# Two-layer conditioned network: mLSTM, gated convolution and MLPs, prompt and samples

A Trainium2 kernel in raw Bass, and a series of changes to it. Each change is traced through the code, then its result is given.

The kernel streams weight columns as numbered tiles of 128 columns through four `raw` slots. The sync engine fetches them, the scalar engine copies the high part to `wh`, GpSimd (for the even tiles before `T_QK` the vector engine) subtracts to get the low part `wl`, and the tensor engine sums three partial products per unit tile into a two-bank slot of `G`. Sixteen-tile groups mix eight unit tiles, which multiply the activations, with four pairs of `ada_w` tiles, which multiply the conditioning vectors into `B4`; the table `MIXED` gives that order to the sync, scalar and tensor engines. The scalar engine evacuates each result and the vector engine drains it. Counting semaphores (`s_raw`, `s_hi`, `s_lo`, `s_used`, `s_ev`, `s_dr`, `s_ae`, `s_at`) order the engines by tile, group or pair number, with a per-pass step inside `Fori` loops.

## The inputs

The reference program's inputs, by name, type and shape:

~~~text
x_prompt: float32 [1, 512, 1024]
x_sample: float32 [8, 4, 1024]
c_prompt: float32 [1, 1024]
c_sample: float32 [8, 1024]
state_mlstm_C: float32 [1, 8, 8, 64, 128]
state_mlstm_n: float32 [1, 8, 8, 64]
state_mlstm_m: float32 [1, 8, 8]
state_conv: float32 [1, 8, 2, 1024]
ada_w: float32 [2, 1024, 6144]
ada_b: float32 [2, 6144]
norm_g: float32 [2, 2, 1024]
final_norm_g: float32 [1024]
mlstm_w_in: float32 [1, 1024, 3088]
mlstm_b_gates: float32 [1, 16]
mlstm_head_g: float32 [1, 1024]
mlstm_w_out: float32 [1, 1024, 1024]
conv_w_in: float32 [1, 1024, 3072]
conv_w: float32 [1, 3, 1024]
conv_w_out: float32 [1, 1024, 1024]
mlp_w_up: float32 [2, 1024, 4096]
mlp_w_down: float32 [2, 4096, 1024]
~~~

## The kernel

This version passes the check below. Parts that the changes do not touch are left out, as marked.

~~~python
import concourse.bass as bass
from concourse import mybir
from contextlib import ExitStack
F32 = mybir.dt.float32
F32R = mybir.dt.float32r
ALU = mybir.AluOpType
ACT = mybir.ActivationFunctionType
AX = mybir.AxisListType
P = 128
D = 1024
KT = D // P
SEQ, SB, ST = 512, 8, 4
PH, SH = SEQ // 2, SB * ST // 2
HALF = PH + SH
TOK = 2 * HALF
NS = SB * ST
NSEQ = 1 + SB
H, DK, DV = 8, 64, 128
DVA = DV + 1
NJ = SEQ // P
EPS = 1e-6
SLOTS, LEAD = 4, 3
NMOD = 6
DFF = 4 * D
QUARTERS = DFF // D
CONVW = 3
UROW = 2 + SEQ + SB * (2 + ST)
LAST_COL = HALF + PH - 1
T_ADA0, T_ADA1 = 0, 8
T_QK, T_V, T_O, T_WOUT = 16, 32, 48, 64
T_MLP0, T_MLP0_LAST = 80, 176
T_CG, T_XT, T_BG, T_COUT = 192, 200, 208, 216
T_MLP1, T_MLP1_LAST, T_END = 224, 272, 288
G_QK, G_V, G_O, G_WOUT, G_MLP0, G_MLP0_LAST = 0, 8, 16, 24, 32, 80
G_CG, G_XT, G_BG, G_COUT, G_MLP1, G_MLP1_LAST = 96, 104, 112, 120, 128, 176
MIXED = ((0, 0), (1, 1), (2, None, 0), (4, 2), (5, 3), (6, None, 1), (8, 4), (9, 5), (10, None, 2),
         (12, 6), (13, None, 3), (15, 7))
X_AFTER = {1: (0, 1), 2: (2, 3), 3: (4, 5), 4: (6, 7)}
X_NORM0, X_Y, X_NORM1, X_NORM2, X_NORM3 = 0, 8, 16, 24, 32
class Count:
    def __init__(self, engine, sem):
        self.engine, self.sem, self.n = engine, sem, 0
    def link(self, ins):
        ins.then_inc(self.sem, 1)
        self.n += 1
        self.engine.wait_ge(self.sem, self.n)
def halves(ap):
    return ap.rearrange("p (h c) -> p h c", h=2)
def prompt(ap):
    return halves(ap)[:, :, 0:PH]
def sample(ap):
    return halves(ap)[:, :, PH:HALF]
def sample4(ap):
    return sample(ap).rearrange("p h (b t) -> p h b t", t=ST)
def col(t):
    return (t // PH) * HALF + t % PH
def build_program(nc, ins, outs):
    ctx = ExitStack()
    with ctx:
        base = (nc.sbuf_base + 63) // 64 * 64
        mark = {"at": base}
        def sb(name, shape, dt=F32, at=None):
            n = 4
            for s in shape[1:]:
                n *= s
            n = (n + 31) // 32 * 32
            if at is None:
                at = mark["at"]
                mark["at"] += n
            return nc.alloc_sbuf_tensor_at(name, shape, dt, offset=at)
        def region(nbytes):
            at = mark["at"]
            mark["at"] += (nbytes + 31) // 32 * 32
            return at
        def sem(name):
            return ctx.enter_context(nc.semaphore(name))
        ROW = TOK * 4
        at_x = region(KT * ROW)
        xT = sb("xT", [P, KT, TOK], at=at_x)
        NUMB = 2080
        PW = sum(SEQ - P * j for j in range(NJ))
# ... lines 82 to 157 left out
        parrow0 = sb("parrow0", [P, P], at=at_f + 12288)
        parrow1 = sb("parrow1", [40, P], at=at_f + 12288 + 512)
        ccol = sb("ccol", [P, KT, NSEQ], at=at_f + 12288 + 1024)
        cexp = sb("cexp", [P, KT, NSEQ], at=at_f + 12288 + 1024 + 512)
        u = sb("u", [P, KT, UROW], at=at_f)
        yc = sb("yc", [P, KT, TOK], at=at_f + KT * UROW * 4)
        crows = sb("crows", [2 * SB, D], at=at_f + KT * UROW * 4 + KT * ROW)
        urows = sb("urows", [2 * NSEQ, D], at=at_f + KT * UROW * 4 + KT * ROW)
        ulast = sb("ulast", [P, KT, 2 * NSEQ], at=at_f + KT * UROW * 4 + KT * ROW + D * 4)
        assert mark["at"] <= nc.sbuf_usable_end, mark["at"] - nc.sbuf_usable_end
        G = ctx.enter_context(nc.psum_tensor("G", [P, 4, 512], F32))
        B = ctx.enter_context(nc.psum_tensor("B", [P, 4, 512], F32))
        B4, B5, B7, B6 = [B[:, i, :] for i in range(4)]
        rstd = B[:, 1:3, 0:HALF]
        SUMS = 500
        def slot(g):
            return G[:, 2 * (g % 2):2 * (g % 2) + 2, 0:HALF]
        xspill = nc.dram_tensor("xspill", [P, KT * TOK], F32, kind="Internal").ap()
        bounce = nc.dram_tensor("bounce", [5, H, NS], F32, kind="Internal").ap()
        s_raw = [sem(f"raw_in{i}") for i in range(SLOTS)]
        s_hi = sem("hi_ready")
        s_lo = [sem("lo_even"), sem("lo_odd")]
        s_used = sem("tile_used")
        s_ev = sem("evacuated")
        s_dr = sem("drained")
        s_mid = sem("drain_mid")
        s_ae = sem("ada_pair_out")
        s_at = sem("ada_cols")
        s_tr = sem("ada_turned")
        s_cmb = sem("ada_mid")
# ... lines 188 to 226 left out
        def at(n, j, per):
            return n if j is None else j * per + n
        def split_wait(eng, t, j, per):
            eng.wait_ge(s_hi, at(t + 1, j, per))
            eng.wait_ge(s_lo[t % 2], at(t // 2 + 1, j, per // 2))
        @block.sync
        def _(sp):
            def fetch(t, w, c, j=None, per=0):
                if t >= SLOTS:
                    sp.wait_ge(s_lo[t % 2], at((t - SLOTS) // 2 + 1, j, per // 2))
                nc.sync.dma_start(raw[:, t % SLOTS], w.rearrange("(k p) n -> p k n", p=P)[:, :, bass.ds(c, P)])\
                    .then_inc(s_raw[t % SLOTS], 16)
            def unit(t0, w, c0, j=None, per=0):
                for m in range(KT):
                    fetch(t0 + m, w, c0 + P * m, j, per)
            def mixed(t0, w, c0, wa, ca, j=None, per=0):
                mixed_part(MIXED, t0, w, c0, wa, ca, j, per)
            def mixed_part(order, t0, w, c0, wa, ca, j=None, per=0):
                for o, m, *pair in order:
                    if m is not None:
                        fetch(t0 + o, w, c0 + P * m, j, per)
                    else:
                        for i in range(2):
                            fetch(t0 + o + i, wa, ca + P * (2 * pair[0] + i), j, per)
            ada = [ins["ada_w"][layer] for layer in range(2)]
            w_in, w_out = ins["mlstm_w_in"][0], ins["mlstm_w_out"][0]
            nc.sync.dma_start(crow[0:1, :], ins["c_prompt"]).then_inc(s_cin, 16)
            nc.sync.dma_start(crow[1:NSEQ, :], ins["c_sample"]).then_inc(s_cin, 16)
            unit(T_ADA0, ada[0], 0)
            unit(T_ADA1, ada[0], D)
            mixed(T_QK, w_in, 0, ada[0], 2 * D)
            sp.wait_ge(s_kx, X_NORM0 + KT)
            for h2 in range(2):
                for b in range(SB):
                    nc.sync.dma_start(C0[DK * h2:DK * (h2 + 1), b, :, 0:DV],
                                      ins["state_mlstm_C"][0, b].rearrange("(a h) d e -> h d a e", h=2)[h2]).then_inc(s_sin, 16)
                nc.sync.dma_start(C0[DK * h2:DK * (h2 + 1), :, :, DV:DVA].rearrange("p b a o -> p (b a) o"),
                                  ins["state_mlstm_n"][0].rearrange("b (a h) d -> h d (b a)", h=2)[h2]
                                  .rearrange("d (b o) -> d b o", o=1)).then_inc(s_sin, 16)
            mixed(T_V, w_in, D, ada[0], 3 * D)
            mixed(T_O, w_in, 2 * D, ada[0], 4 * D)
            mixed_part(MIXED[:3], T_WOUT, w_out, 0, ada[0], 5 * D)
            sp.wait_ge(s_cud, 1)
            for h2 in range(2):
                for b in range(SB):
                    nc.sync.dma_start(outs[6][0, b].rearrange("(a h) d e -> h d a e", h=2)[h2],
                                      C0[DK * h2:DK * (h2 + 1), b, :, 0:DV]).then_inc(s_out, 16)
                nc.sync.dma_start(outs[7][0].rearrange("b (a h) d -> h d (b a)", h=2)[h2].rearrange("d (b o) -> d b o", o=1),
                                  C0[DK * h2:DK * (h2 + 1), :, :, DV:DVA].rearrange("p b a o -> p (b a) o")).then_inc(s_out, 16)
            sp.wait_ge(s_y, H)
            sp.wait_ge(s_num, H)
            for k in range(KT):
                nc.sync.dma_start(xT[:, k, :], xspill[:, k * TOK:(k + 1) * TOK]).then_inc(s_back, 16)
            mixed_part(MIXED[3:], T_WOUT, w_out, 0, ada[0], 5 * D)
            up, down = ins["mlp_w_up"], ins["mlp_w_down"]
            def down_rows(layer, quarter):
                return down[layer, bass.ds(quarter * D, D), :]
            with sp.Fori(0, QUARTERS - 1) as j:
                mixed(T_MLP0, up[0], j * D + D, ada[1], j * D, j, 32)
                mixed(T_MLP0 + 16, down_rows(0, j + 1), 0, ada[1], j * D + 3 * D, j, 32)
            unit(T_MLP0_LAST, up[0], 0)
            unit(T_MLP0_LAST + 8, down_rows(0, 0), 0)
            cw = ins["conv_w_in"][0]
            unit(T_CG, cw, D)
            unit(T_XT, cw, 2 * D)
            unit(T_BG, cw, 0)
            unit(T_COUT, ins["conv_w_out"][0], 0)
            with sp.Fori(0, QUARTERS - 1) as j:
                unit(T_MLP1, up[1], j * D + D, j, 16)
                unit(T_MLP1 + 8, down_rows(1, j + 1), 0, j, 16)
# ... lines 297 to 305 left out
        def _(act):
            chain = Count(act, s_a)
            def hi(t, j=None, per=0):
                if t >= T_END:
                    return
                act.wait_ge(s_raw[t % SLOTS], at(16 * (t // SLOTS + 1), j, per // SLOTS * 16))
                if t >= SLOTS:
                    act.wait_ge(s_used, at(t - SLOTS + 1, j, per))
                nc.scalar.activation(wh[:, t % SLOTS], raw[:, t % SLOTS], ACT.Copy).then_inc(s_hi, 1)
            def to_stage(func, free=None, **kw):
                def evac(t, g, j, per_t, per_g):
                    act.wait_ge(s_used, at(t + 1, j, per_t))
                    if g >= 2:
                        act.wait_ge(s_dr, at(g - 1, j, per_g))
                    nc.scalar.activation(halves(stage[g % 2][:, :]), slot(g), func, **kw).then_inc(s_ev, 1)
                return evac
            def to_v(t, g, j, per_t, per_g):
                act.wait_ge(s_used, t + 1)
                act.wait_ge(s_dr, g - 1)
                nc.scalar.activation(vs[g % 2][:, :].rearrange("p (h c) -> p h c", h=2), slot(g)[:, :, PH:HALF], ACT.Copy)
                nc.scalar.activation(halves(stage[g % 2][:, :]), slot(g), ACT.Copy).then_inc(s_ev, 1)
            def to_qk(t, g, j, per_t, per_g):
                m = g - G_QK
                act.wait_ge(s_used, t + 1)
                dst = qT if m < 4 else kT
                nc.scalar.activation(halves(dst[:, m % 4, :]), slot(g), ACT.Copy).then_inc(s_ev, 1)
            def to_u(t, g, j, per_t, per_g):
                m = g - G_CG
                act.wait_ge(s_used, t + 1)
                ps = slot(g)
                nc.scalar.activation(u[:, m, 2:2 + SEQ].rearrange("p (h c) -> p h c", h=2),
                                     ps[:, :, 0:PH], ACT.Copy)
                nc.scalar.activation(
                    u[:, m, 2 + SEQ:UROW].rearrange("p (h b t) -> p h b t", h=2, t=2 + ST)[:, :, :, 2:2 + ST],
                    ps[:, :, PH:HALF].rearrange("p h (b t) -> p h b t", t=ST), ACT.Copy).then_inc(s_ev, 1)
            def ada_pair(t, pair, k, j=None, per_t=0, per_k=0):
                act.wait_ge(s_used, at(t + 2, j, per_t))
                if k >= 4:
                    act.wait_ge(s_tr, at(k // 4, j, per_k // 4))
                nc.scalar.activation(modrow[:, 2 * P * pair:2 * P * (pair + 1)], B4[0:2 * NSEQ, 0:2 * P], ACT.Copy)\
                    .then_inc(s_ae, 1)
            def ada_cols(n, j=None, per=0):
                act.wait_ge(s_tr, at(n + 1, j, per))
                if n >= 1:
                    act.wait_ge(s_cmb, at(n, j, per))
                nc.scalar.activation(modps[:, :, :], B6[:, 0:KT * 2 * NSEQ].rearrange("p (k c) -> p k c", k=KT),
                                     ACT.Copy).then_inc(s_at, 1)
            def unit(t0, g0, evac, j=None, per_t=0, per_g=0):
                for m in range(KT):
                    hi(t0 + m + LEAD, j, per_t)
                    evac(t0 + m, g0 + m, j, per_t, per_g)
            def mixed(t0, g0, n, evac, j=None, per_t=0, per_g=0, per_n=0, after={}):
                for o, m, *pair in MIXED:
                    t = t0 + o
                    if t != T_QK:
                        hi(t + LEAD, j, per_t)
                    if m is None:
                        hi(t + 1 + LEAD, j, per_t)
                        ada_pair(t, pair[0], 4 * n + pair[0], j, per_t, 4 * per_n)
                        continue
                    evac(t, g0 + m, j, per_t, per_g)
                    if m in after:
                        after[m]()
                ada_cols(n, j, per_n)
            def norm_hi(n, layer, which):
                def samples():
                    act.wait_ge(s_sm, n + 1)
                    nc.scalar.activation(Xh[:, :, :].rearrange("p k (h c) -> p k h c", h=2)[:, :, :, PH:HALF],
                                         samp[:, :, :].rearrange("p k (h c) -> p k h c", h=2), ACT.Copy).then_inc(s_smh, 1)
                sc, sh = layer * NMOD + 3 * which + 1, layer * NMOD + 3 * which
                if n == 0:
                    samples()
                for k in range(KT):
                    if n == 0:
                        nc.scalar.activation(prompt(Xh[:, k, :]), prompt(xn[:, k, :]), ACT.Identity,
                                             bias=modT[:, sh, k, 0:1], scale=gain[:, k, 0:1]).then_inc(s_hhi, 1)
                        continue
                    act.wait_ge(s_hh, KT * (n - 1) + k + 1)
                    nc.scalar.activation(prompt(Xh[:, k, :]), prompt(hb[k % 2][:, :]), ACT.Identity,
                                         bias=modT[:, sh, k, 0:1]).then_inc(s_hhi, 1)
                    if k == 0:
                        samples()
# ... lines 388 to 421 left out
            def rows_prompt():
                act.wait_ge(s_rv, 2)
                nc.scalar.activation(rows[5][:, :], rows[0][:, :], ACT.Exp, scale=-1.0).then_inc(s_ra, 1)
                for hf in range(2):
                    nc.scalar.activation(rows[1][:, hf * HALF:hf * HALF + PH], rows[3][:, hf * HALF:hf * HALF + PH],
                                         ACT.Exp, bias=rows[4][:, LAST_COL:LAST_COL + 1])
            def rows_sample():
                act.wait_ge(s_rv, 3)
                nc.scalar.activation(sample(rows[1][:, :]), sample(rows[1][:, :]), ACT.Exp)
                nc.scalar.activation(sample(rows[2][:, :]), sample(rows[2][:, :]), ACT.Exp).then_inc(s_ra, 1)
            def bounce_out():
                act.wait_ge(s_ra, 3)
                for i, r in enumerate((3, 1, 5, 4, 2)):
                    nc.scalar.dma_start(bounce[i].rearrange("h (a c) -> h a c", a=2), sample(rows[r][:, :])).then_inc(s_bo, 16)
                nc.scalar.dma_start(outs[4][0, 0, :].rearrange("(h o) -> h o", o=1), rows[0][:, LAST_COL:LAST_COL + 1])\
                    .then_inc(s_bo, 16)
                for hf in range(2):
                    nc.scalar.dma_start(outs[8][0, 4 * hf:4 * hf + 4].rearrange("b h -> h b"),
                                        sample4(rows[0][:, :])[:, hf, :, ST - 1]).then_inc(s_bo, 16)
            def bounce_in():
# ... lines 442 to 449 left out
                for h2 in range(2):
                    pair = bounce[2].rearrange("(a h) s -> h s a", h=2)
                    nc.scalar.dma_start(enm_s[NS * h2:NS * (h2 + 1), :], pair[h2]).then_inc(s_bi, 16)
                    pair = bounce[4:5].rearrange("o (a h) s -> h o a s", h=2)
                    nc.scalar.dma_start(einter_s[DK * h2:DK * (h2 + 1), :, :],
                                        pair[h2].broadcast_to((DK, H // 2, NS))).then_inc(s_bi, 16)
            def sample_decay():
                act.wait_ge(s_sp, 1)
                nc.scalar.activation(dec_s[:, :, :], dec_s[:, :, :], ACT.Exp).then_inc(s_sd, 1)
# ... lines 459 to 504 left out
            nc.scalar.activation(
                u[:, :, 2 + SEQ:UROW].rearrange("p k (b t) -> p k b t", t=2 + ST)[:, :, :, 0:2],
                B6[:, 0:KT * 2 * SB].rearrange("p (k b r) -> p k b r", k=KT, r=2), ACT.Copy).then_inc(s_cre, 1)
            unit(T_CG, G_CG, to_u)
            unit(T_XT, G_XT, to_stage(ACT.Copy))
# ... lines 510 to 524 left out
            for m in range(KT):
                act.wait_ge(s_ft, m + 1)
                nc.scalar.activation(yrow[:, :, m * P:m * P + P], G[:, m % 4, :].rearrange("p (j c) -> p j c", j=NJ), ACT.Copy)
                nc.scalar.activation(yrow_s[:, :, m * P:m * P + P],
                                     (B4, B6)[m % 2][0:SH, 0:2 * P].rearrange("p (j c) -> p j c", j=2), ACT.Copy).then_inc(s_fo, 1)
        @block.gpsimd
        def _(pool):
            chain = Count(pool, s_p)
            def lo(t, j=None, per=0):
                if t >= T_END:
                    return
                pool.wait_ge(s_hi, at(t + 1, j, per))
                nc.gpsimd.tensor_tensor(wl[:, t % SLOTS], raw[:, t % SLOTS], wh[:, t % SLOTS].bitcast(F32),
                                        ALU.subtract).then_inc(s_lo[t % 2], 1)
            def lows(t0, t1, j=None, per=0):
                for t in range(t0, t1):
                    lo(t, j, per)
            def norm_power(n):
                pool.wait_ge(s_stat, n + 1)
                nc.gpsimd.tensor_tensor(rms[:, 1, :], rms[:, 0, :], mhalf[:, :], ALU.pow).then_inc(s_rms, 1)
# ... lines 545 to 625 left out
        def _(dve):
            chain = Count(dve, s_v)
            V = nc.vector
            mids = {"n": 0}
            def mid(ins_, j=None, per=0):
                ins_.then_inc(s_mid, 1)
                mids["n"] += 1
                dve.wait_ge(s_mid, at(mids["n"], j, per))
            def drain_square(hi_out, lo_out, other):
                def drain(m, g, j, per):
                    dve.wait_ge(s_ev, at(g + 1, j, per))
                    dve.wait_ge(s_dr, at(g, j, per))
                    s = stage[g % 2][:, :]
                    o = s if other is None else other[:, m, :]
                    V.tensor_tensor(hi_out[:, m, :], s, o, ALU.mult)
                    mid(V.tensor_tensor(sqb[:, :], s, o, ALU.mult), j, per)
                    V.tensor_tensor(lo_out[:, m, :], sqb[:, :], hi_out[:, m, :].bitcast(F32), ALU.subtract)\
                        .then_inc(s_dr, 1)
                return drain
# ... lines 645 to 662 left out
            def squares(m, n):
                if m == 0:
                    if n >= 1:
                        dve.wait_ge(s_kx, (X_NORM0, X_NORM1, X_NORM2, X_NORM3)[n - 1] + KT)
                    chain.link(V.tensor_tensor(acc[:, :], xT[:, m, :], xT[:, m, :], ALU.mult))
                else:
                    chain.link(V.tensor_tensor(sqb[:, :], xT[:, m, :], xT[:, m, :], ALU.mult))
                    ins_ = V.tensor_tensor(acc[:, :], acc[:, :], sqb[:, :], ALU.add)
                    if m == KT - 1:
                        ins_.then_inc(s_acc, 1)
                    else:
                        chain.link(ins_)
            def unit(g0, drain, j=None, per=0):
                for m in range(KT):
                    drain(m, g0 + m, j, per)
            def combine(n, dst, bias_col, j=None, per=0):
                dve.wait_ge(s_at, at(n + 1, j, per))
                if n >= 1:
                    dve.wait_ge(s_mod, at(n, j, per))
                V.tensor_tensor(modsum[:, :, :], modps[:, :, 0:NSEQ], modps[:, :, NSEQ:2 * NSEQ], ALU.add)\
                    .then_inc(s_cmb, 1)
                dve.wait_ge(s_cmb, at(n + 1, j, per))
                V.tensor_tensor(modT[:, dst, :, :], modsum[:, :, :],
                                par0[:, bass.ds(bias_col, KT)].unsqueeze(2).broadcast_to((P, KT, NSEQ)), ALU.add)\
                    .then_inc(s_mod, 1)
            def norm_diag(n):
                dve.wait_ge(s_sum, n + 1)
                V.tensor_scalar(rms[:, 0, :], B6[:, SUMS:SUMS + NJ + 1], 1.0 / D, EPS, ALU.mult, ALU.add).then_inc(s_stat, 1)
                dve.wait_ge(s_rms, n + 1)
                V.tensor_tensor(diag[:, :, :], ident[:, :].unsqueeze(1).broadcast_to((P, NJ + 1, P)),
                                rms[:, 1, :].unsqueeze(2).broadcast_to((P, NJ + 1, P)), ALU.mult).then_inc(s_diag, 1)
            seq_cols = lambda t: t[:, :, 1:NSEQ].unsqueeze(3).broadcast_to((P, KT, SB, ST))
            samples_of = lambda t: t[:, :, :].rearrange("p k (h c) -> p k h c", h=2)[:, :, :, PH:HALF]
            X_OF = (X_NORM0, X_NORM1, X_NORM2, X_NORM3)
            def norm_gain(n, layer, which):
                sc = layer * NMOD + 3 * which + 1
                dve.wait_ge(s_mod, (2, 5, 12, 12)[n])
                if n >= 1:
                    dve.wait_ge(s_kx, X_OF[n - 1] + KT)
                chain.link(V.tensor_scalar(gain[:, :, :], modT[:, sc, :, :], 1.0, None, ALU.add))
                gcol = 96 + (layer * 2 + which) * KT
                chain.link(V.tensor_tensor(gain[:, :, :], gain[:, :, :],
                                           par0[:, gcol:gcol + KT].unsqueeze(2).broadcast_to((P, KT, NSEQ)), ALU.mult))
            def norm_samples(n, layer, which):
                sh = layer * NMOD + 3 * which
                by_seq = samp[:, :, :].rearrange("p k (b t) -> p k b t", t=ST)
                chain.link(V.tensor_tensor(by_seq, by_seq, seq_cols(gain), ALU.mult))
                V.tensor_tensor(by_seq, by_seq, seq_cols(modT[:, sh]), ALU.add).then_inc(s_sm, 1)
            def norm_samples_lo(n):
                dve.wait_ge(s_smh, n + 1)
                V.tensor_tensor(samples_of(Xl), samp[:, :, :].rearrange("p k (h c) -> p k h c", h=2),
                                samples_of(Xh).bitcast(F32), ALU.subtract)
            def norm_apply(n, layer, which):
# ... lines 716 to 719 left out
                def scaled(k):
                    if k >= 2:
                        dve.wait_ge(s_kx, X_OF[n] + k - 1)
                    V.scalar_tensor_tensor(prompt(hb[k % 2][:, :]), prompt(xT[:, k, :]), gain[:, k, 0:1],
                                           rstd[:, :, 0:PH], ALU.mult, ALU.mult).then_inc(s_hh, 1)
                scaled(0)
                chain.link(V.tensor_tensor(samp[:, :, :].rearrange("p k (h c) -> p k h c", h=2), samples_of(xT),
# ... lines 727 to 743 left out
            for n, t0 in enumerate((T_ADA0, T_ADA1)):
                for t in range(t0, t0 + KT, 2):
# ... lines 746 to 749 left out
                    if pair == 1:
                        dve.wait_ge(s_pt, 1)
                        V.tensor_copy(par0[:, :], B7[:, 0:P])
                        V.tensor_copy(par1[:, :], B7[:, P:P + 40]).then_inc(s_ptd, 1)
                        dve.wait_ge(s_ptd, 1)
                    if pair == 2:
# ... lines 756 to 787 left out
            R = [r[:, :] for r in rows]
# ... lines 789 to 822 left out
            def turned(dst, dst_s):
                nvt["n"] += 1
                dve.wait_ge(s_vt, nvt["n"])
                V.tensor_copy(dst, B7[:, :].rearrange("p (j c) -> p j c", j=NJ))
                V.tensor_copy(dst_s, B5[0:NS, 0:P]).then_inc(s_vtd, 1)
            dve.wait_ge(s_ra, 3)
            dve.wait_ge(s_tt, 1)
            V.tensor_copy(tok[:, :, :, :], B7[:, 0:3 * NJ * H].rearrange("p (a j h) -> p a j h", a=3, j=NJ)).then_inc(s_ttd, 1)
            dve.wait_ge(s_spill, 16)
            for m in range(KT):
# ... lines 833 to 841 left out
            for m in range(KT):
                nvt["n"] += 1
                dve.wait_ge(s_vt, nvt["n"])
                V.tensor_copy(vtok[:, :, m, 0:DV], B7[:, :].rearrange("p (j c) -> p j c", j=NJ))
                V.tensor_copy(vtok_s[:, m, 0:DV], B5[0:NS, 0:P]).then_inc(s_dr, 1)
            combine(3, 3, 3 * KT)
            dve.wait_ge(s_dr, G_O)
            KS = DK ** -0.5
# ... lines 850 to 900 left out
            for a in range(H // 2):
# ... lines 902 to 905 left out
                for b in range(SB):
# ... lines 907 to 909 left out
                    for h2 in range(2):
                        pr = slice(DK * h2, DK * (h2 + 1))
                        last = V.scalar_tensor_tensor(C0[pr, b, a, :], C0[pr, b, a, :],
                                                      einter_s[pr, a, ST * b + ST - 1:ST * b + ST],
                                                      bank[pr, h2 * DVA:(h2 + 1) * DVA], ALU.mult, ALU.add)
                    last.then_inc(s_cud, 1) if n == SB * H // 2 - 1 else last.then_inc(s_kam, 1)
            dve.wait_ge(s_sht, 1)
            V.tensor_tensor(og[:, :, :].rearrange("p k (h c) -> p k h c", h=2)[:, :, :, PH:HALF],
                            og[:, :, :].rearrange("p k (h c) -> p k h c", h=2)[:, :, :, PH:HALF],
                            B6[:, 0:H * NS].rearrange("p (k h c) -> p k h c", k=H, h=2), ALU.mult).then_inc(s_sp, 1)
            for h in range(H + 2):
                if h < H:
# ... lines 922 to 996 left out
            start = mids["n"]
            with dve.Fori(0, QUARTERS - 1) as j:
                unit(G_MLP1, drain_square(Hh, Hl, None), j, 16)
                unit(G_MLP1 + 8, residual(NMOD + 5), j, 16)
# ... lines 1001 to 1004 left out
            norm_diag(4)
            dve.wait_ge(s_root, 5)
            for m in range(KT):
                if m >= 2:
                    dve.wait_ge(s_ft, m - 1)
                V.scalar_tensor_tensor(halves(hb[m % 2][:, :]), halves(xT[:, m, :]), par1[:, m:m + 1], rstd, ALU.mult, ALU.mult)\
                    .then_inc(s_fy, 1)
        @block.tensor
        def _(pe):
            mm = nc.tensor.matmul
            def turn(out, in_, n):
                return nc.tensor.transpose(out, in_, ident[0:n, 0:n])
            def tile(t, g, xh, xl, j, per_t, per_g):
                s = t % SLOTS
                split_wait(pe, t, j, per_t)
                if g >= 2:
                    pe.wait_ge(s_ev, at(g - 1, j, per_g))
                for k in range(KT):
                    first, final = k == 0, k == KT - 1
                    for w, x, st, en in ((wh, xh, first, False), (wh, xl, False, False), (wl, xh, False, final)):
                        for hf in range(2):
                            last = mm(G[:, 2 * (g % 2) + hf, 0:HALF], w[:, s, k, :], x[:, k, hf * HALF:(hf + 1) * HALF],
                                      start=st, stop=en)
                last.then_inc(s_used, 1)
            def tile_pair(t, g, xh, xl, j, per_t, per_g, ready):
                for o in range(2):
                    split_wait(pe, t + o, j, per_t)
                    if g + o >= 2:
                        pe.wait_ge(s_ev, at(g + o - 1, j, per_g))
                for k in range(KT):
                    ready(k)
                    first, final = k == 0, k == KT - 1
                    for o in range(2):
                        s, q = (t + o) % SLOTS, 2 * ((g + o) % 2)
                        for w, x, st, en in ((wh, xh, first, False), (wh, xl, False, False), (wl, xh, False, final)):
                            for hf in range(2):
                                last = mm(G[:, q + hf, 0:HALF], w[:, s, k, :], x[:, k, hf * HALF:(hf + 1) * HALF],
                                          start=st, stop=en)
                        if final:
                            last.then_inc(s_used, 1)
            def ada_pair(t, k, j=None, per_t=0, per_k=0):
                split_wait(pe, t, j, per_t)
                split_wait(pe, t + 1, j, per_t)
                if k >= 1:
                    pe.wait_ge(s_ae, at(k, j, per_k))
                s = t % SLOTS
                for kk in range(KT):
                    for w in (wh, wl):
                        last = mm(B4[0:2 * NSEQ, 0:2 * P], c2[:, kk, :], w[:, s:s + 2, kk, :],
                                  start=(kk == 0 and w is wh), stop=(kk == KT - 1 and w is wl))
                last.then_inc(s_used, 2)
            def ada_turn(n, j=None, per=0):
                if j is None:
                    pe.wait_ge(s_ae, 4 * (n + 1))
                for m in range(KT):
                    last = turn(B6[:, m * 2 * NSEQ:(m + 1) * 2 * NSEQ], modrow[:, m * P:(m + 1) * P], 2 * NSEQ)
                last.then_inc(s_tr, 1)
            def unit(t0, g0, xh, xl, j=None, per_t=0, per_g=0, ready=None):
                tile_pair(t0, g0, xh, xl, j, per_t, per_g, ready)
                for m in range(2, KT):
                    tile(t0 + m, g0 + m, xh, xl, j, per_t, per_g)
            def mixed(t0, g0, n, xh, xl, ready, j=None, per_t=0, per_g=0, per_n=0, post=None):
                for o, m, *pair in MIXED:
                    t = t0 + o
                    if m is None:
                        ada_pair(t, 4 * n + pair[0], j, per_t, 4 * per_n)
                        continue
                    if m == 0 and ready is not None:
                        tile_pair(t, g0, xh, xl, j, per_t, per_g, ready)
                    if m <= 1 and ready is not None:
                        continue
                    if j is not None and m == KT - 1:
                        pe.wait_ge(s_ae, at(4 * (n + 1), j, 4 * per_n))
                    tile(t, g0 + m, xh, xl, j, per_t, per_g)
                    if post is not None:
                        post(m)
                ada_turn(n, j, per_n)
            def stats(n):
                pe.wait_ge(s_acc, n + 1)
                pe.wait_ge(s_at, (1, 6, 12, 12, 12)[n])
                for jt, c in enumerate((*range(0, NJ * P, P), TOK - P)):
                    last = mm(B6[:, SUMS + jt:SUMS + jt + 1], acc[:, c:c + P], ones[:, 0:1], start=True, stop=True)
                last.then_inc(s_sum, 1)
            def spread(n):
                pe.wait_ge(s_diag, n + 1)
                for bank, c, jt, o, w in ((B5, 0, 0, 0, P), (B5, P, 1, 0, P), (B5, 2 * P, 2, 0, SH),
                                          (B7, 0, 2, SH, P - SH), (B7, P - SH, 3, 0, P),
                                          (B7, 2 * P - SH, 4, P - 2 * SH, 2 * SH)):
                    last = mm(bank[:, c:c + w], ones[:, :], diag[:, jt, o:o + w], start=True, stop=True)
                last.then_inc(s_root, 1)
            def x_ready(x0):
                return lambda k: pe.wait_ge(s_kx, x0 + k + 1)
            def drained(g0, j=None, per=0):
                return lambda k: pe.wait_ge(s_dr, at(g0 + k + 1, j, per))
            pe.wait_ge(s_const, 1)
            pe.wait_ge(s_cin, 32)
            for k in range(KT):
                last = turn(B5[:, k * NSEQ:(k + 1) * NSEQ], crow[:, k * P:(k + 1) * P], NSEQ)
            last.then_inc(s_ct, 1)
            pe.wait_ge(s_cs, 1)
            for n, t0 in enumerate((T_ADA0, T_ADA1)):
                for m in range(0, KT, 2):
                    pair = (t0 + m) // 2
                    ada_pair(t0 + m, pair)
                    if pair == 0:
                        pe.wait_ge(s_pin, 80)
                        turn(B7[:, 0:P], parrow0[:, :], P)
                        turn(B7[:, P:P + 40], parrow1[:, :], 40).then_inc(s_pt, 1)
                    if pair == 1:
                        pe.wait_ge(s_xin, 80)
                        for k in range(KT):
                            last = turn(B6[:, k * NS:(k + 1) * NS], xin[0:NS, NJ, k * P:(k + 1) * P], NS)
                        last.then_inc(s_xst, 1)
                    for k in X_AFTER.get(pair, ()):
                        if k >= 4:
                            pe.wait_ge(s_xe, k - 3)
                        for jt in range(NJ):
                            last = turn(G[:, k % 4, jt * P:(jt + 1) * P], xin[:, jt, k * P:(k + 1) * P], P)
                        last.then_inc(s_xt, 1)
                    if pair == 5:
                        pe.wait_ge(s_ptd, 1)
                        stats(0)
                    if pair == 6:
                        spread(0)
                if n == 0:
                    pe.wait_ge(s_xse, 1)
                ada_turn(n)
            pe.wait_ge(s_gs, 2)
            pe.wait_ge(s_xe, KT)
            for k in range(KT):
                pe.wait_ge(s_kx, X_NORM0 + k + 1)
                for w, x, st, en in ((gh, Xh, k == 0, False), (gh, Xl, False, False), (gl, Xh, False, k == KT - 1)):
                    for hf, bank in enumerate((B5, B7)):
                        last = mm(bank[0:40, 0:HALF], w[:, k, :], x[:, k, hf * HALF:(hf + 1) * HALF], start=st, stop=en)
            last.then_inc(s_gp, 1)
            def post_k(m):
                if m == 3:
                    pe.wait_ge(s_ra, 3)
                    pe.wait_ge(s_rv, 3)
                    for i, r in enumerate((3, 1, 5)):
                        for jt in range(NJ):
                            c = (i * NJ + jt) * H
                            last = turn(B7[:, c:c + H], rows[r][:, col(jt * P):col(jt * P) + P], H)
                    last.then_inc(s_tt, 1)
                if m >= 5:
# ... lines 1150 to 1153 left out
            def turned_free():
                n = nt["n"]
                if n == 0:
                    pe.wait_ge(s_ttd, 1)
                elif n <= 4:
                    pe.wait_ge(s_vtd, n)
                else:
                    pe.wait_ge(s_dr, G_V + n - 4)
                nt["n"] += 1
            def turn_k(n):
                pe.wait_ge(s_dr, G_QK + 4 + n + 1)
                turned_free()
                for jt in range(NJ):
                    turn(B7[:, jt * P:(jt + 1) * P], kT[:, n, col(jt * P):col(jt * P) + P], P)
                turn(B5[0:NS, 0:P], ks[:, n, :], P).then_inc(s_vt, 1)
            def turn_v(m):
                pe.wait_ge(s_ev, G_V + m + 1)
                turned_free()
                st_ = stage[(G_V + m) % 2]
                for jt in range(NJ):
                    turn(B7[:, jt * P:(jt + 1) * P], st_[:, col(jt * P):col(jt * P) + P], P)
                turn(B5[0:NS, 0:P], vs[(G_V + m) % 2][:, :], P).then_inc(s_vt, 1)
            def post_v(m):
                if m >= 1:
                    turn_v(m - 1)
                if m == KT - 1:
                    turn_v(m)
# ... lines 1181 to 1183 left out
            pe.wait_ge(s_dr, G_O)
            pe.wait_ge(s_at, 5)
            for h in (*range(0, H, 2), *range(1, H, 2)):
                pr = slice(DK * (h % 2), DK * (h % 2) + DK)
# ... lines 1188 to 1200 left out
            last.then_inc(s_spv, 1)
            pe.wait_ge(s_ae, 20)
            for a in range(H // 2):
                for b in range(SB):
                    n = SB * a + b
                    pe.wait_ge(s_kam, 9 * a + 1 + (b - 1 if b >= 2 else 0))
                    mm((B4, B5)[n % 2][:, 0:2 * DVA], kam[:, b, :], vtok_s[:, 2 * a:2 * a + 2, :].rearrange("p h e -> p (h e)"),
                       start=True, stop=True).then_inc(s_cu, 1)
            pe.wait_ge(s_sp, 5)
            pe.wait_ge(s_at, 5)
            for a in range(H // 2):
                last = turn(B6[:, a * 2 * NS:(a + 1) * 2 * NS], hs[0:2 * NS, a, :], 2 * NS)
# ... lines 1213 to 1216 left out
            for h in range(H + 2):
                if h < H:
                    hm, pr = h // 2, slice(DK * (h % 2), DK * (h % 2) + DK)
                    if h:
                        pe.wait_ge(s_d, NJ * h)
                    mm(B4[:, :], sel[:, h, :], negMp[:, :], start=True, stop=True).then_inc(s_bc, 1)
                    for i in range(NJ):
                        if h:
# ... lines 1225 to 1270 left out
            pe.wait_ge(s_crin, 16)
            pe.wait_ge(s_at, 12)
            for k in range(KT):
                last = turn(B6[:, k * 2 * SB:(k + 1) * 2 * SB], crows[:, k * P:(k + 1) * P], 2 * SB)
# ... lines 1275 to 1310 left out
STORES_STATE = 2 * (SB + 1) + 2
N_STORES = STORES_STATE + 2 + KT + 1
_INS = ["x_prompt", "x_sample", "c_prompt", "c_sample", "state_mlstm_C", "state_mlstm_n", "state_mlstm_m", "state_conv",
        "ada_w", "ada_b", "norm_g", "final_norm_g", "mlstm_w_in", "mlstm_b_gates", "mlstm_head_g", "mlstm_w_out",
        "conv_w_in", "conv_w", "conv_w_out", "mlp_w_up", "mlp_w_down"]
_OUTS = [(1, SEQ, D), (SB, ST, D), (1, 1, H, DK, DV), (1, 1, H, DK), (1, 1, H), (1, 1, 2, D),
         (1, SB, H, DK, DV), (1, SB, H, DK), (1, SB, H), (1, SB, 2, D)]
def kernel(**inputs):
# ... lines 1319 to 1323 left out
    for name in _INS:
        a = np.ascontiguousarray(inputs[name])
        arrays[f"in_{name}"] = a
        args[name] = nc.dram_tensor(f"in_{name}", a.shape, mybir.dt.from_np(a.dtype), kind="ExternalInput").ap()
    outs = [nc.dram_tensor(f"out_{i}", s, F32, kind="ExternalOutput").ap() for i, s in enumerate(_OUTS)]
# ... lines 1329 to 1332 left out
~~~

## The check

Each version is built for the chip and then run in the instruction-level simulator with its race detector on. The run must end, and the outputs must be finite and agree with the reference within bounds. A version can fail by a data race (a PSUM bank conflict among them), a semaphore race, a deadlock, NaN or inf, wrong values, a read of memory that it has not written, or a refusal by the build. The simulator fills memory that was never written with NaN and refuses most reads of bytes that still belong to an earlier tile.

## Change 1, to the kernel above

~~~diff
--- before.py
+++ after.py
@@ -167,8 +167,8 @@
         assert mark["at"] <= nc.sbuf_usable_end, mark["at"] - nc.sbuf_usable_end
         G = ctx.enter_context(nc.psum_tensor("G", [P, 4, 512], F32))
         B = ctx.enter_context(nc.psum_tensor("B", [P, 4, 512], F32))
-        B4, B5, B7, B6 = [B[:, i, :] for i in range(4)]
-        rstd = B[:, 1:3, 0:HALF]
+        B4, B5, B6, B7 = [B[:, i, :] for i in range(4)]
+        rstd = B[:, 1:4:2, 0:HALF]
         SUMS = 500
         def slot(g):
             return G[:, 2 * (g % 2):2 * (g % 2) + 2, 0:HALF]
~~~

The change exchanges the PSUM banks named `B6` and `B7` within `B` and redefines `rstd` with a step of two banks. Two things are to be checked: whether `rstd` covers exactly the columns of `B5` and `B7` that `spread` writes, in the same half order, and whether every other use of these banks goes through their names without relying on their position in `B`.

Under the new unpacking, indices 1 and 3 of `B` are `B5` and `B7`, and `B[:, 1:4:2, 0:HALF]` takes exactly those, in that order. `HALF` is 272. `spread` writes `B5` columns 0 to 127, 128 to 255 and 256 to 271, then `B7` columns 0 to 111, 112 to 239 and 240 to 271, so all 272 columns of each are written. `B5` receives token columns 0 to 271 and `B7` columns 272 to 543, which is the h = 0, 1 order of `halves`. The step of two banks is 1024 elements along one partition, inside the 2048-element row, so `rstd` reads what `spread` wrote.

`stats` writes and `norm_diag` reads `B6[:, SUMS...]`; `ada_turn` and `ada_cols` share `B6[:, 0:...]`; `turn_k` and `turned` share `B7` and `B5`; the pairs `(B5, B7)` and `(B4, B6)[m % 2]` choose by name. Each name is a 512-column fp32 view, one whole 2 KiB bank. Writers, readers and the waits between them move to the other bank together, and each matmul output still lies in one bank.

Verdict: it passes the check.

Result: the version passed the check.

## Change 2, to the kernel above

~~~diff
--- before.py
+++ after.py
@@ -277,7 +277,11 @@
             sp.wait_ge(s_num, H)
             for k in range(KT):
                 nc.sync.dma_start(xT[:, k, :], xspill[:, k * TOK:(k + 1) * TOK]).then_inc(s_back, 16)
-            mixed_part(MIXED[3:], T_WOUT, w_out, 0, ada[0], 5 * D)
+            for m in range(2, KT, 2):
+                for i in range(2):
+                    fetch(T_WOUT + 2 * m + i, ada[0], 5 * D + P * (m + i))
+                for i in range(2):
+                    fetch(T_WOUT + 2 * m + 2 + i, w_out, P * (m + i))
             up, down = ins["mlp_w_up"], ins["mlp_w_down"]
             def down_rows(layer, quarter):
                 return down[layer, bass.ds(quarter * D, D), :]
~~~

The change replaces the second `mixed_part` call for `T_WOUT` on the sync engine with explicit fetches that alternate two `ada[0]` tiles and two `w_out` tiles. Two things are to be checked: whether tiles `T_WOUT + 4` to `T_WOUT + 15` are each fetched once in ascending order, and whether each holds the weights that `tile` and `ada_pair` expect at that number.

With `T_WOUT` = 64, the loop m = 2, 4, 6 fetches tiles 68 to 71, 72 to 75 and 76 to 79. Each is fetched once and in ascending order, following 64 to 67 from `MIXED[:3]`. The slots `t % SLOTS` and the `s_raw` counts therefore advance correctly, and every wait downstream is met.

`MIXED[3:]`, which the scalar and tensor engines' `mixed` still walk, makes 68 and 69 unit tiles m = 2, 3; 70 and 71 pair 1; 72 and 73 m = 4, 5; 74 and 75 pair 2; 76 m = 6; 77 and 78 pair 3; 79 m = 7. The loads put `ada[0]` blocks in 68, 69, 72, 73, 76 and 77, and `w_out` blocks in 70, 71, 74, 75, 78 and 79. Tile 77 gets ada block 7 where pair 3 wants block 6; only 79 holds what is expected.

`tile` thus multiplies activations by ada weights for output features 256 to 895, and `ada_pair` fills `modrow` columns 256 to 1023 with wrong products. The residual stream and the last modulation row of layer 0 are wrong.

Verdict: it gives wrong values.

Result: the version gave wrong values.

~~~text
output 0 (1, 512, 1024): relative error 1.167e+00 (under 2e-2 is asked for); farthest at (0, 169, 474): -17.812456130981445 for 16.094823837280273
output 1 (8, 4, 1024): relative error 1.114e+00 (under 2e-2 is asked for); farthest at (1, 3, 362): 10.717121124267578 for -15.971187591552734
output 2 (1, 1, 8, 64, 128): relative error 2.754e-06 (under 2e-2 is asked for); farthest at (0, 0, 0, 42, 121): 4.11272668838501 for 4.112715721130371
output 3 (1, 1, 8, 64): relative error 2.297e-06 (under 2e-2 is asked for); farthest at (0, 0, 6, 31): 1.2322490215301514 for 1.2322551012039185
output 4 (1, 1, 8): relative error 2.671e-06 (under 2e-2 is asked for); farthest at (0, 0, 1): 2.6592636108398438 for 2.6592485904693604
[cut]
~~~

## Change 3, to the kernel above

~~~diff
--- before.py
+++ after.py
@@ -1064,24 +1064,29 @@
                 for m in range(2, KT):
                     tile(t0 + m, g0 + m, xh, xl, j, per_t, per_g)
             def mixed(t0, g0, n, xh, xl, ready, j=None, per_t=0, per_g=0, per_n=0, post=None):
-                for o, m, *pair in MIXED:
-                    t = t0 + o
-                    if m is None:
-                        ada_pair(t, 4 * n + pair[0], j, per_t, 4 * per_n)
+                if j is None and ready is None and post is None:
+                    with pe.Fori(0, 2) as i:
+                        for m in range(0, SLOTS, 2):
+                            ada_pair(t0 + 2 * m, 4 * n + m // 2, i, 2 * SLOTS, 2)
+                            for o in range(2):
+                                tile(t0 + 2 * m + 2 + o, g0 + m + o, xh, xl, i, 2 * SLOTS, SLOTS)
+                    ada_turn(n)
+                    return
+                for m in range(0, KT, 2):
+                    t = t0 + 2 * m
+                    ada_pair(t, 4 * n + m // 2, j, per_t, 4 * per_n)
+                    if m == 0 and ready is not None:
+                        tile_pair(t + 2, g0, xh, xl, j, per_t, per_g, ready)
                         continue
-                    if m == 0 and ready is not None:
-                        tile_pair(t, g0, xh, xl, j, per_t, per_g, ready)
-                    if m <= 1 and ready is not None:
-                        continue
-                    if j is not None and m == KT - 1:
-                        pe.wait_ge(s_ae, at(4 * (n + 1), j, 4 * per_n))
-                    tile(t, g0 + m, xh, xl, j, per_t, per_g)
-                    if post is not None:
-                        post(m)
+                    for i in range(2):
+                        if j is not None and m + i == KT - 1:
+                            pe.wait_ge(s_ae, at(4 * (n + 1), j, 4 * per_n))
+                        tile(t + 2 + i, g0 + m + i, xh, xl, j, per_t, per_g)
+                        if post is not None:
+                            post(m + i)
                 ada_turn(n, j, per_n)
             def stats(n):
                 pe.wait_ge(s_acc, n + 1)
-                pe.wait_ge(s_at, (1, 6, 12, 12, 12)[n])
                 for jt, c in enumerate((*range(0, NJ * P, P), TOK - P)):
                     last = mm(B6[:, SUMS + jt:SUMS + jt + 1], acc[:, c:c + P], ones[:, 0:1], start=True, stop=True)
                 last.then_inc(s_sum, 1)
~~~

The change rewrites the tensor engine's `mixed` to take two ada tiles before two unit tiles, partly in a `Fori` loop, and removes the `s_at` wait from `stats`. Two things are to be checked: whether `stats` writes `B6` only when `ada_cols` is not reading that bank, and whether `ada_pair` and `tile` read slots of `wh` and `wl` holding the weights they expect.

`stats` keeps only `pe.wait_ge(s_acc, n + 1)`, which `squares` raises from `xT` with no count from `ada_cols`. For n = 1 the deleted count was 6. It covered `ada_cols(5)`, which reads `B6` columns 0 to 143, while `stats` writes columns 500 to 504 of that bank. `stats` no longer asks for that order, but it belongs to `T_WOUT`, tiles 64 to 79.

The sync engine still walks `MIXED`, so tiles 16 and 17 hold `w_in` columns and 18 and 19 hold ada columns. The tensor engine now takes 16 as a pair and 18 as unit m = 0. Its products are wrong, which shows only in the outputs.

A fault at `T_QK` comes first. The eight earlier pairs leave `s_used` at 16, and `ada_pair` on 16 raises it to 18. The scalar engine's `to_qk` for tile 16 needs 17, passes, and reads `slot(0)`, banks 0 and 1 of `G`. The tensor engine, skipping the `s_ev` wait at g = 0, writes tile 18 into those banks. The Trainium skill's page "PSUM — Partial Sum Buffer" counts such unordered access to one bank and quadrant as a collision.

Verdict: it fails with a data race.

Result: the version failed with a data race.

~~~text
PsumBankConflict: PSUM bank conflict (core 0): Activation READ(G) and the earlier PE WRITE(G) both use PSUM bank 0, partitions 0-31, and nothing orders them: the earlier instruction is PE instruction #306 and engine Activation is only synchronized with PE instructions through #269. Two engines may not access one 2048-byte PSUM bank within the same 32-partition quadrant at the same time, reads included and whether or not their bytes overlap (here partitions 0-127 on PE and 0-127 on Activation): the bank is one single-ported RAM per partition and the hardware does not arbitrate. On trn2 the NEFF runs to completion and NRT reports TRAINIUM_NC_ERROR_TYPE_PSUM_COLLISION (NRT_EXEC_COMPLETED_WITH_ERR, code 1004), a colliding read can return corrupted data and a colliding Activation or DVE write is mostly dropped; measured for every pairing of a PE write, an Activation read or write and a DVE read or write in one block, clean across quadrants and across banks. Order the two with a semaphore wait, or put them on different banks. (neuron-cc's scheduler fences such pairs, in a pass concourse does not run; Tile serializes the accesses to each PSUM bank.)
[cut]
~~~
